# A change to a kernel

A Trainium2 kernel in Tile. Each change is traced through the code before it is run; then its result is given, and at the end why.

## The inputs

From the reference program:

~~~python
D_MODEL = 1024
BATCH = 1
SEQ = 2048
DEPTH = 1
GRID_W = 64
CTX_LEN = 256
EPS = 1e-6
HY_WIDTH = 256
HY_SHORT = 3
HY_ORDER = 2
HY_BANDS = 16
HY_EMB = 1 + 2 * HY_BANDS
HY_HIDDEN = 64
HY_TARGET = 1e-2
HY_FAST_DECAY = 0.3
HY_SLOW_DECAY = 1.5
HY_MIN_DECAY = math.log(HY_TARGET) / HY_SLOW_DECAY
HY_MAX_DECAY = math.log(HY_TARGET) / HY_FAST_DECAY
HY_FILTER_STD = 0.005
HY_COLS = 3 * HY_WIDTH
SSD_HEADS = 8
SSD_HEAD_DIM = 64
SSD_WIDTH = SSD_HEADS * SSD_HEAD_DIM
SSD_GROUPS = 2
SSD_HPG = SSD_HEADS // SSD_GROUPS
SSD_STATE = 128
SSD_CONV = 3
SSD_CHUNK = 128
SSD_XBC = SSD_WIDTH + 2 * SSD_GROUPS * SSD_STATE
SSD_COLS = SSD_WIDTH + SSD_XBC + 2 * SSD_HEADS
ATTN_HEADS = 4
ATTN_KV_HEADS = 2
ATTN_REP = ATTN_HEADS // ATTN_KV_HEADS
ATTN_HEAD_DIM = 64
ATTN_WIDTH = ATTN_HEADS * ATTN_HEAD_DIM
ATTN_KV_WIDTH = ATTN_KV_HEADS * ATTN_HEAD_DIM
ATTN_BLOCK = 128
ROPE_BASE = 10000.0
ATTN_COLS = ATTN_WIDTH + 2 * ATTN_KV_WIDTH
D_IN = HY_COLS + SSD_COLS + ATTN_COLS
~~~

The reference program's inputs, by name, type and shape:

~~~text
x: float32 [1, 2048, 1024]
c: float32 [1, 1024]
ctx: float32 [1, 256, 1024]
c_ctx: float32 [1024]
w_mod: float32 [1, 1024, 6144]
b_mod: float32 [1, 6144]
w_in: float32 [1, 1024, 2832]
hy_conv_w: float32 [1, 3, 768]
hy_conv_b: float32 [1, 768]
hy_ffn_w1: float32 [1, 33, 64]
hy_ffn_b1: float32 [1, 64]
hy_ffn_w2: float32 [1, 64, 64]
hy_ffn_b2: float32 [1, 64]
hy_ffn_w3: float32 [1, 64, 1024]
hy_freq: float32 [1, 64]
hy_bias: float32 [1, 2, 256]
ssd_conv_w: float32 [1, 3, 1024]
ssd_conv_b: float32 [1, 1024]
ssd_dt_bias: float32 [1, 2, 8]
ssd_a_log: float32 [1, 2, 8]
ssd_d: float32 [1, 8]
ssd_norm_w: float32 [1, 512]
attn_q_norm: float32 [1, 64]
attn_k_norm: float32 [1, 64]
w_out: float32 [1, 1024, 1024]
ln1_g: float32 [1, 1024]
ln1_b: float32 [1, 1024]
ffn_w_up: float32 [1, 1024, 5632]
ffn_conv_w: float32 [1, 3, 5632]
ffn_conv_b: float32 [1, 5632]
ffn_w_down: float32 [1, 2816, 1024]
ln2_g: float32 [1, 1024]
ln2_b: float32 [1, 1024]
~~~

## The kernel

This version passes the check below. Parts that the changes do not touch are left out, as marked.

~~~python
import math
from contextlib import ExitStack
import numpy as np
import concourse.bass as bass
import concourse.tile as tile
from concourse import mybir
from concourse.masks import make_identity
F32 = mybir.dt.float32
F32R = mybir.dt.float32r
AF = mybir.ActivationFunctionType
ALU = mybir.AluOpType
AX = mybir.AxisListType
PSUM = bass.MemoryType.PSUM
DRAM = bass.MemoryType.DRAM
P = 128
D = 1024
T = 2048
TC = 256
TT = T + TC
NT = TT // P
# ... lines 21 to 34 left out
def shape_constants():
    f32 = np.float32
    c = {}
    rows = T // 64
# ... lines 39 to 44 left out
    m = np.arange(2 * T)
    pos = np.where(m < T, m, (2 * T - m) % T)
    t = np.linspace(0.0, 1.0, T, dtype=f32)[pos]
    w = (f32(2.0 * math.pi / T) * np.arange(T, dtype=f32)).astype(f32)[pos]
# ... lines 49 to 51 left out
    c["feats"] = feats.T.astype(f32)
    nt = -t.astype(np.float64)
    nt[T] = -1e30
    c["ntime"] = nt.reshape(P, 32).astype(f32)
    lo, hi = math.log(1e-2) / 1.5, math.log(1e-2) / 0.3
    c["delta"] = np.abs(np.linspace(lo, hi, 256, dtype=f32))[None]
# ... lines 58 to 61 left out
    for k1 in range(1, 64):
        th = 2 * np.pi * ((n1 * k1) % P) / P
        fa[:, 2 * k1], fa[:, 2 * k1 + 1] = np.cos(th), -np.sin(th)
# ... lines 65 to 68 left out
    c["idft_a"] = fa.T[:, :64]
    n2 = np.arange(32)[:, None]
    k2 = np.arange(32)[None, :]
    tf = np.zeros((33, P, P))
    ti = np.zeros((33, P, P))
    for og in range(33):
# ... lines 75 to 80 left out
        for e, k in enumerate(ks):
            if k is None:
                continue
            k1, qr, qi = k
            th = 2 * np.pi * ((n2 * (k1 + P * k2)) % 4096) / 4096
            co, si = np.cos(th), np.sin(th)
            g = (1.0 if k1 in (0, 64) else 2.0) / 4096
            re, im = slice(32 * e, 32 * e + 32), slice(64 + 32 * e, 96 + 32 * e)
            r = slice(32 * qr, 32 * qr + 32)
            tf[og, r, re], tf[og, r, im] = co, -si
            ti[og, re, r], ti[og, im, r] = g * co.T, -g * si.T
            if qi is not None:
                r = slice(32 * qi, 32 * qi + 32)
                tf[og, r, re], tf[og, r, im] = si, co
                ti[og, re, r], ti[og, im, r] = g * si.T, g * co.T
    og = [0, 32] + list(range(1, 32))
# ... lines 97 to 108 left out
class SSD:
    def __init__(self, build, pool):
# ... lines 111 to 120 left out
        s.copy(self.identr, build.ident)
        self.neg = []
        for nm in ("neg_u", "neg_l"):
# ... lines 124 to 126 left out
            s.copy(m, f)
# ... lines 128 to 131 left out
        s.copy(self.eye2, f)
        self.selp = t([P, 16, 64], F32R, name="selp")
        v = self.eye2.bitcast(F32).unsqueeze(2).to_broadcast([P, 16, 64])
        s.copy(self.selp, v)
# ... lines 136 to 153 left out
        sh = [P, NT, 16]
        self.acum, self.dec, self.wst, self.lb = (t(sh, F32, name=n) for n in ("acum", "dec", "wst", "lb"))
    def work(self, name, bufs, dt=F32, w=512):
        return self.pool.tile([P, w], dt, name=name, tag=name, bufs=bufs)
    def steps(self, i0, n):
# ... lines 159 to 161 left out
        sh, cs = [P, n, 16], slice(i0, i0 + n)
        def tmp(name):
            return pool.tile([P, 10, 16], F32, name=name, tag=name, bufs=1)[:, :n]
        x, e, u, w, dt = (tmp("sp" + c) for c in "xeuwd")
        tt(out=x, in0=self.b.dt_all[:, cs], in1=self.bias.unsqueeze(1).to_broadcast(sh), op=ALU.add)
# ... lines 167 to 178 left out
        tt(out=da, in0=dt, in1=self.am.unsqueeze(1).to_broadcast(sh), op=ALU.mult)
# ... lines 180 to 184 left out
        acum, wst = self.acum[:, cs], self.wst[:, cs]
        v.tensor_copy(acum, ps)
        tt(out=self.lb[:, cs], in0=u, in1=acum, op=ALU.subtract)
        ps = self.b.psx()[:, :n * 16].rearrange("p (c h) -> p c h", h=16)
        nc.tensor.matmul(ps, lhsT=self.ones, rhs=da, start=True, stop=True)
        s.activation(self.dec[:, cs], ps, AF.Exp)
# ... lines 191 to 206 left out
    def state(self, bt, xw):
        ps = self.b.psx()
        for gi in range(2):
            gs = slice(gi * 256, (gi + 1) * 256)
            self.b.nc.tensor.matmul(ps[:, gs], lhsT=bt[:, gi * P:(gi + 1) * P], rhs=xw[:, gs], start=True, stop=True)
# ... lines 212 to 218 left out
    def advance(self, h, c, d, st):
        t = self.decayed(h, c, d)
        hn = self.work("h", 6)
        self.b.nc.vector.tensor_tensor(out=hn, in0=t, in1=st, op=ALU.add)
# ... lines 223 to 237 left out
    def prefetch(self, sc):
        nc, b = self.b.nc, self.b
        cs = slice(sc * 512, (sc + 1) * 512)
        xs = [self.load_x(4 * sc + i + 2) for i in range(4)]
        bc = []
        for gi in range(2):
            b_, c_ = self.work("bsc", 2), self.work("csc", 3)
            nc.sync.dma_start(b_, b.d_B[gi][:, cs])
            nc.sync.dma_start(c_, b.d_C[gi][:, cs])
            bc.append((b_, c_))
        return xs, bc
    def off_diagonal(self, d, pr, at, hs, c_):
        nc, b = self.b.nc, self.b
        ps = b.psx()
        nc.tensor.matmul(ps, lhsT=self.selp[:, 4 * d + pr], rhs=at, start=True, stop=True)
# ... lines 253 to 255 left out
        for i in range(4):
            nc.tensor.matmul(po[:, i * P:(i + 1) * P], lhsT=hs[i][:, pr * P:(pr + 1) * P],
# ... lines 258 to 260 left out
    def rows(self, sc):
# ... lines 262 to 267 left out
        b.lo(nc.vector, at[32:48], ps[:16], at[0:16])
        return at
    def forward(self, sc):
# ... lines 271 to 274 left out
        cs = slice(sc * 512, (sc + 1) * 512)
# ... lines 276 to 279 left out
        for i in range(4):
# ... lines 281 to 283 left out
            if c0 + i < NT - 1:
                self.hf = self.advance(self.hf, c0 + i, 0, self.state(xs[i][1], xw[0]))
            if c0 + i > 2:
                st = self.work("sb", 2)
                s.copy(st, self.state(xs[i][1], xw[1]))
                s.dma_start(b.d_sb[4 * sc + i], st)
            yield
        mats = {}
        def scores(gi):
            ps = b.psx()
            for i in range(4):
                ks = slice(i * P, (i + 1) * P)
                nc.tensor.matmul(ps[:, ks], lhsT=bc[gi][0][:, ks], rhs=bc[gi][1][:, ks], start=True, stop=True)
            sm = self.work("sm", 2)
            s.copy(sm, ps)
            return sm
        def decays(h):
            ws = []
            for d in range(2):
# ... lines 303 to 308 left out
                for i in range(4):
                    ks = slice(i * P, (i + 1) * P)
# ... lines 311 to 318 left out
        def diagonal(h):
# ... lines 320 to 323 left out
            for i in range(4):
                ks = slice(i * P, (i + 1) * P)
                nc.tensor.matmul(yd[64 * e:64 * e + 64, ks], lhsT=xs[i][0][:, h * 64:(h + 1) * 64],
                                 rhs=mats[h][:, ks], start=True, stop=True)
        def pair(pr):
            xT = self.work("xT", 2)
            nc.sync.dma_start(xT, b.d_xT[pr][:, cs])
            y = self.work("y", 2)
            stt(y, xT, self.dcol[:, pr:pr + 1], yd, op0=ALU.mult, op1=ALU.add)
            ea = self.off_diagonal(0, pr, at, hfs, bc[pr // 2][1])
            g.tensor_tensor(out=y, in0=y, in1=ea, op=ALU.add)
            g.dma_start(b.d_yp[pr][:, cs], y)
# ... lines 336 to 349 left out
    def backward(self):
# ... lines 351 to 354 left out
        def load(sc):
            cs = slice(sc * 512, (sc + 1) * 512)
            cm = [self.work("csc", 3) for _ in range(2)]
            for gi in range(2):
                nc.sync.dma_start(cm[gi], b.d_C[gi][:, cs])
# ... lines 360 to 365 left out
        def load_yz(sc, pr):
            cs = slice(sc * 512, (sc + 1) * 512)
            y, z = self.work("y", 2), self.work("xT", 2)
            nc.sync.dma_start(y, b.d_yp[pr][:, cs])
            nc.sync.dma_start(z, b.d_z[pr][:, cs])
# ... lines 371 to 375 left out
        for sc in range(3, -1, -1):
            cs = slice(sc * 512, (sc + 1) * 512)
# ... lines 378 to 386 left out
            for gi in range(2):
                gated, sqs = [], []
                for pr in (2 * gi, 2 * gi + 1):
                    y, z = yz
                    if sc or pr < 3:
                        yz = load_yz(sc, pr + 1) if pr < 3 else load_yz(sc - 1, 0)
                    ea = self.off_diagonal(1, pr, at, hbs, cm[gi])
# ... lines 394 to 402 left out
                if gi == 1 and sc > 0:
# ... lines 404 to 411 left out
                for pr in (2 * gi, 2 * gi + 1):
                    o = self.work("sb", 2)
                    stt(o, gated[pr % 2], self.nw[:, pr:pr + 1], rn, op0=ALU.mult, op1=ALU.mult)
                    os_.append((pr, o))
                yield
                for pr, o in os_:
                    s.dma_start(b.d_m[2 + pr][:, cs], o)
class Build:
# ... lines 420 to 428 left out
    def lo(self, eng, dst, src, hi):
        eng.tensor_tensor(out=dst, in0=src, in1=hi.bitcast(F32), op=ALU.subtract)
    def transpose(self, out, in_):
        n = in_.shape[0]
        self.nc.tensor.transpose(out=out, in_=in_, identity=self.ident[:n, :n])
    def load_cols(self, pool, dst, src, n):
        nc = self.nc
        rows = pool.tile([n, P], F32, name="lc_rows", tag="lc_rows", bufs=1)
        nc.sync.dma_start(rows, src.rearrange("(n p) -> n p", p=P))
        ps = self.aux()
        self.transpose(ps[:, :n], rows)
        nc.vector.tensor_copy(dst, ps[:, :n])
# ... lines 441 to 446 left out
    def tick(self, n=1):
        self.credit += n * self.rate
        n, self.credit = int(self.credit), self.credit % 1
        while n and self.bg:
            try:
                next(self.bg[0])
                n -= 1
            except StopIteration:
                self.bg.pop(0)
# ... lines 456 to 465 left out
    def finish_chains(self):
        while self.chains:
            self.advance()
            self.tick(2)
    def drain(self):
        self.rate = 1.0
        while self.bg:
            self.tick()
    def run(self, upto=99):
# ... lines 475 to 477 left out
        with ExitStack() as es:
            self.dram = es.enter_context(tc.tile_pool(name="scratch", bufs=1, space=DRAM))
            self.const = es.enter_context(tc.tile_pool(name="const", bufs=1))
            self.scratch()
            self.constants()
            with ExitStack() as e2:
                self.ps_x = e2.enter_context(tc.tile_pool(name="ps_x", bufs=2, space=PSUM))
                self.ps_y = e2.enter_context(tc.tile_pool(name="ps_y", bufs=1, space=PSUM))
                with ExitStack() as e3:
                    self.ps_in = e3.enter_context(tc.tile_pool(name="ps_in", bufs=3, space=PSUM))
                    self.ps_aux = e3.enter_context(tc.tile_pool(name="ps_aux", bufs=2, space=PSUM))
                    self.projections(upto)
                if upto >= 6:
                    self.bg.append(self.load_wout())
                if upto >= 5:
                    self.attention()
                self.drain()
            if upto >= 6:
                self.h2pool = es.enter_context(tc.tile_pool(name="h2", bufs=1))
                self.fwpool = es.enter_context(tc.tile_pool(name="fw", bufs=1))
                self.ps_t = es.enter_context(tc.tile_pool(name="ps_t", bufs=2, space=PSUM))
                self.h2_columns()
                self.outproj()
# ... lines 501 to 513 stand in the diff
        self.d_B = d("d_B", [2, P, T])
        self.d_C = d("d_C", [2, P, T])
        self.d_Bt = d("d_Bt", [NT, P, 256])
        self.d_sb = d("d_sb", [16, P, 512])
        self.d_yp = d("d_yp", [4, P, T])
        self.d_hy = [d(f"d_hy{i}", [P, 16, 256]) for i in range(3)]
        self.d_m = d("d_m", [8, P, T])
        self.d_x1 = [d(f"d_x1_{i}", [P, D]) for i in range(NT - 2)]
        self.d_mod = d("d_mod", [4, D])
        self.d_nm = d("d_nm", [HEADS, T])
        self.d_kx = d("d_kx", [P, 32, 512])
        self.d_ks = d("d_ks", [192, 33, 512])
        self.d_ax = [d(f"d_ax{o}", [P, 32, 256]) for o in range(2)]
        self.d_zx = [d(f"d_zx{o}", [P, 32, 256]) for o in range(2)]
    def constants(self):
        nc, a, c = self.nc, self.a, self.const
        self.ident = c.tile([P, P], F32, name="ident")
        make_identity(nc, self.ident)
        self.dt_all = c.tile([P, NT, 16], F32, name="dt_all")
        self.mhalf = c.tile([P, 8], F32, name="mhalf")
        nc.vector.memset(self.mhalf, -0.5)
        self.s2 = c.tile([P, KD, 2], F32, name="s2")
        self.modc = c.tile([P, 16, 2], F32, name="modc")
    def projections(self, upto):
        tc = self.tc
        right = dict(side="right", reuse_waits="tile")
        hcpool = tc.alloc_tile_pool(name="hc", bufs=1, side="right")
        self.bg.append(self.filters())
        with tc.tile_pool(name="hT", bufs=1) as hpool:
            h = [hpool.tile([P, KD, 1026], F32R, name="h" + e) for e in "hl"]
            self.h = {0: [hcpool.tile([P, KD, TC], F32R, name="hc" + e) for e in "hl"], 1: h, 2: h}
            with tc.tile_pool(name="mod", bufs=2, reuse_waits="tile") as pool:
                self.mod_first(pool)
                self.make_h(pool, 0)
                self.make_h(pool, 1)
            self.conv_weights(hpool)
            with tc.tile_pool(name="ipc", bufs=2, reuse_waits="tile") as pool:
                with tc.tile_pool(name="ipa", bufs=2, reuse_waits="tile") as pa:
                    self.proj_tokens(pa, 0, (0, 1))
                    self.proj_tokens(pa, 1, (0, 1))
                    self.finish_chains()
                self.proj_ssd(pool, (0, 1))
                self.drain()
                hcpool.release()
                self.spool = tc.alloc_tile_pool(name="ssd", bufs=1, **right)
                ssd = SSD(self, self.spool)
                self.bg.append(self.ssd_first(ssd))
                self.rate = SSD_RATE
                self.proj_hyena(pool, 1)
                self.make_h(pool, 2)
                self.proj_ssd(pool, (2,))
                self.proj_hyena(pool, 2)
            with tc.tile_pool(name="ipa", bufs=2, reuse_waits="tile") as pa:
                self.proj_tokens(pa, 0, (2,))
                self.rate = 1.0
                self.bg.append(self.ssd_second(ssd))
                self.proj_tokens(pa, 1, (2,))
# ... lines 571 to 580 left out
        yield from ssd.forward(2)
        yield from ssd.forward(3)
        yield from ssd.backward()
        self.spool.release()
        yield from self.hyena()
    def mod_first(self, pool):
        nc, a, s2 = self.nc, self.a, self.s2
        craw = pool.tile([2, D], F32, name="craw", bufs=1)
        nc.sync.dma_start(craw[0:1, :], a["c"])
        nc.sync.dma_start(craw[1:2, :], a["c_ctx"].rearrange("(o d) -> o d", o=1))
        nc.scalar.activation(craw, craw, AF.Silu)
        ps = self.aux()
        for j in range(KD):
            self.transpose(ps[:, 2 * j:2 * j + 2], craw[:, j * P:(j + 1) * P])
        nc.vector.tensor_copy(s2, ps[:, :2 * KD])
        row = pool.tile([2, 2048], F32, name="modrow", bufs=1)
        nc.sync.dma_start(row, a["b_mod"][0:1, 0:2048].to_broadcast([2, 2048]))
        pm = self.ps_in.tile([P, 512], F32, name="ps_mod", tag="mm")
        for j in range(KD):
            w = pool.tile([P, 2048], F32, name="wmod", bufs=4)
            nc.sync.dma_start(w, a["w_mod"][0, j * P:(j + 1) * P, 0:2048])
            for b in range(4):
                nc.tensor.matmul(pm[32 * b:32 * b + 2], lhsT=s2[:, j, :], rhs=w[:, b * 512:(b + 1) * 512],
                                 start=j == 0, stop=j == KD - 1)
            self.tick()
        for b in range(4):
            bs = slice(b * 512, (b + 1) * 512)
            nc.vector.tensor_tensor(out=row[:, bs], in0=pm[32 * b:32 * b + 2], in1=row[:, bs], op=ALU.add)
        ps = self.aux()
        for j in range(16):
            self.transpose(ps[:, 2 * j:2 * j + 2], row[:, j * P:(j + 1) * P])
        nc.vector.tensor_copy(self.modc[:, 0:8, :], ps[:, 0:16].rearrange("p (j e) -> p j e", e=2))
        nc.vector.tensor_scalar(self.modc[:, 8:16, :], ps[:, 16:32].rearrange("p (j e) -> p j e", e=2),
                                1.0, None, op0=ALU.add)
    def mod_rest(self, pool):
        nc, a, s2 = self.nc, self.a, self.s2
        for v in range(4):
            bm2 = pool.tile([1, D], F32, name="bm2", bufs=1)
            c0 = 2048 + v * D
            nc.sync.dma_start(bm2, a["b_mod"][0:1, c0:c0 + D])
            ps = self.psy()
            for j in range(KD):
                w = pool.tile([P, D], F32, name="wmod2", bufs=2)
                nc.sync.dma_start(w, a["w_mod"][0, j * P:(j + 1) * P, c0:c0 + D])
                for b in range(2):
                    nc.tensor.matmul(ps[32 * b:32 * b + 1], lhsT=s2[:, j, 0:1], rhs=w[:, b * 512:(b + 1) * 512],
                                     start=j == 0, stop=j == KD - 1)
                yield
            for b in range(2):
                bs = slice(b * 512, (b + 1) * 512)
                nc.vector.tensor_tensor(out=bm2[:, bs], in0=ps[32 * b:32 * b + 1], in1=bm2[:, bs], op=ALU.add)
# ... lines 632 to 634 left out
    def make_h(self, pool, blk):
        nc, a = self.nc, self.a
        hh, hl = self.h[blk]
        src = a["ctx"][0] if blk == 0 else a["x"][0]
# ... lines 639 to 647 left out
        for c0, parts in groups:
            xs = []
            for k, (tok, n) in enumerate(parts):
# ... lines 651 to 654 left out
                nc.sync.dma_start(x[:n], src[tok:tok + n, :])
                xs.append((x, n))
            wd = sum(n for _, n in parts)
            for j in range(KD):
# ... lines 659 to 661 left out
                    self.transpose(ps[:, o:o + n], x[:n, j * P:(j + 1) * P])
                    o += n
                tmp = pool.tile([P, 512], F32, name="htmp", tag="tst", bufs=2)
                self.tick()
                nc.scalar.activation(tmp[:, :wd], ps[:, :wd], AF.Identity,
                                     scale=self.modc[:, 8 + j, e:e + 1], bias=self.modc[:, j, e:e + 1])
                cs = slice(c0, c0 + wd)
                if j % 2:
                    nc.scalar.copy(hh[:, j, cs], tmp[:, :wd])
                    self.lo(nc.vector, hl[:, j, cs], tmp[:, :wd], hh[:, j, cs])
                else:
                    nc.vector.tensor_copy(hh[:, j, cs], tmp[:, :wd])
                    self.lo(nc.gpsimd, hl[:, j, cs], tmp[:, :wd], hh[:, j, cs])
    def proj_tokens(self, pool, part, blks):
        nc, a = self.nc, self.a
        w_in = a["w_in"][0]
        nh = 4 if part == 0 else 2
        g = pool.tile([P, 64], F32, name="gqk", tag=f"gqk{part}", bufs=1)
        nc.gpsimd.dma_start(g, a["attn_q_norm" if part == 0 else "attn_k_norm"].to_broadcast([P, 64]))
        if part == 0:
            self.rope = [pool.tile([P, 8, 32], F32, name="r" + e, bufs=1) for e in "cs"]
# ... lines 683 to 688 stand in the diff
            qr = pool.tile([P, 4, 64], F32, name="qr", bufs=4)
            tt(out=qr[:, :nh], in0=s3, in1=s3, op=ALU.mult)
            ss = pool.tile([P, 4], F32, name="ss")
            nc.vector.tensor_reduce(ss[:, :nh], qr[:, :nh], axis=AX.X, op=ALU.add)
            nc.vector.tensor_scalar(ss[:, :nh], ss[:, :nh], 1.0 / 64, EPS, op0=ALU.mult, op1=ALU.add)
            r = pool.tile([P, 4], F32, name="rst", bufs=3)
            gt(out=r[:, :nh], in0=ss[:, :nh], in1=self.mhalf[:, :nh], op=ALU.pow)
            yield
            qn = qr if blk == 0 else pool.tile([P, 4, 64], F32, name="qn", bufs=2)
            tt(out=qn[:, :nh], in0=s3, in1=r[:, :nh].unsqueeze(2).to_broadcast([P, nh, 64]), op=ALU.mult)
            tt(out=qn[:, :nh], in0=qn[:, :nh], in1=g.unsqueeze(1).to_broadcast([P, nh, 64]), op=ALU.mult)
            if blk > 0:
                x1, x2 = qn[:, :nh, 0:32], qn[:, :nh, 32:64]
                cb = rc[:, (i - 2) % 8, :].unsqueeze(1).to_broadcast([P, nh, 32])
                sb = rs[:, (i - 2) % 8, :].unsqueeze(1).to_broadcast([P, nh, 32])
                t1 = pool.tile([P, 4, 32], F32, name="rt1")
                t2 = pool.tile([P, 4, 32], F32, name="rt2")
                gt(out=t2[:, :nh], in0=x1, in1=sb, op=ALU.mult)
                gt(out=qr[:, :nh, 32:64], in0=x2, in1=cb, op=ALU.mult)
                tt(out=t1[:, :nh], in0=x2, in1=sb, op=ALU.mult)
                tt(out=qr[:, :nh, 0:32], in0=x1, in1=cb, op=ALU.mult)
                yield
                tt(out=qr[:, :nh, 0:32], in0=qr[:, :nh, 0:32], in1=t1[:, :nh], op=ALU.subtract)
                tt(out=qr[:, :nh, 32:64], in0=qr[:, :nh, 32:64], in1=t2[:, :nh], op=ALU.add)
            yield
            pt = self.aux()
# ... lines 715 to 727 stand in the diff
        for j in range(KD):
            wf = pool.tile([P, 272], F32, name="waf")
            nc.sync.dma_start(wf[:, :w], w_in[j * P:(j + 1) * P, c0:c0 + w])
            nc.scalar.copy(wh[:, j, :w], wf[:, :w])
            self.lo(nc.vector, wl[:, j, :w], wf[:, :w], wh[:, j, :w])
        for blk in blks:
            hh, hl = self.h[blk]
            tiles = range(2) if blk == 0 else range(8 * blk - 6, 8 * blk + 2)
            base = 2 if blk == 2 else 0
            for n, i in enumerate(tiles):
                ts = slice(base + n * P, base + (n + 1) * P)
                ps = self.ps_in.tile([P, 512], F32, name="ps_a", tag="mm")
                self.mm3(ps[:, :w], [(hh[:, j, ts], hl[:, j, ts], wh[:, j, :w], wl[:, j, :w]) for j in range(KD)])
                self.tick(2)
                raw = pool.tile([P, 272], F32, name="raw", bufs=3)
                nc.scalar.copy(raw[:, :w], ps[:, :w])
                self.advance()
                if part == 0:
                    nc.vector.tensor_copy(self.dt_all[:, i, :], raw[:, 0:16])
                    if blk == 0:
# ... lines 748 to 754 stand in the diff
    def conv_weights(self, pool):
        a = self.a
        self.cw = {}
        for nm, n, wname, bname in (("s", 8, "ssd_conv_w", "ssd_conv_b"), ("h", 6, "hy_conv_w", "hy_conv_b")):
            t = pool.tile([P, 4, n], F32, name="cw" + nm, bufs=1)
            for k in range(3):
                self.load_cols(pool, t[:, k, :], a[wname][0, k], n)
            self.load_cols(pool, t[:, 3, :], a[bname][0], n)
            self.cw[nm] = t
    def load_w(self, pool, c0):
        nc = self.nc
        wf = pool.tile([P, KD, P], F32, name="wf", bufs=1)
        nc.sync.dma_start(wf, self.a["w_in"][0][:, c0:c0 + P].rearrange("(j p) c -> p j c", p=P))
        wh = pool.tile([P, KD, P], F32R, name="wh")
        wl = pool.tile([P, KD, P], F32R, name="wl")
        nc.scalar.copy(wh, wf)
        self.lo(nc.vector, wl, wf, wh)
        return wh, wl
    def proj(self, w, blk, h0, n):
        hh, hl = self.h[blk]
        ps = self.ps_in.tile([P, 512], F32, name="ps_p", tag="mm")
        hs = slice(h0, h0 + n)
        self.mm3(ps[:, :n], [(w[0][:, j], w[1][:, j], hh[:, j, hs], hl[:, j, hs]) for j in range(KD)])
        self.tick()
        return ps[:, :n]
    def proj_u(self, pool, w, blk):
        nc = self.nc
        u = pool.tile([P, 1028], F32, name="u", tag="u")
        if blk == 0:
            nc.vector.memset(u[:, 0:1], 0.0)
            nc.vector.memset(u[:, TC + 1:TC + 2], 0.0)
            nc.scalar.copy(u[:, 1:TC + 1], self.proj(w, 0, 0, TC))
# ... lines 787 to 789 left out
        for c in range(3):
            nc.scalar.copy(u[:, o + 342 * c:o + 342 * (c + 1)], self.proj(w, blk, 342 * c, 342))
        return u, 1 - o
    def proj_ssd(self, pool, blks):
        nc = self.nc
        t = self.cw["s"]
        def conv(blk, j, u, o):
# ... lines 797 to 805 left out
            if blk > 0:
                dst = self.d_xT[j] if j < 4 else self.d_B[j - 4] if j < 6 else self.d_C[j - 6]
                nc.scalar.dma_start(dst[:, 1024 * (blk - 1):1024 * blk], yy)
            if j < 6:
                self.later(lambda: turn(blk, j, y, n // P))
        def turn(blk, j, y, nt):
            c0 = 0 if blk == 0 else 8 * blk - 6
            for b in range(0, nt, 4):
                m = min(4, nt)
                pt = self.aux()
                for i in range(m):
                    self.transpose(pt[:, i * P:(i + 1) * P], y[:, (b + i) * P:(b + i + 1) * P])
                st = pool.tile([P, 512], F32, name="tst", tag="tst", bufs=2).rearrange("p (n c) -> p n c", c=P)
                nc.scalar.copy(st[:, :m], pt[:, :m * P].rearrange("p (n c) -> p n c", c=P))
                dst = self.d_xt[c0 + b:c0 + b + m, :, j * P:(j + 1) * P] if j < 4 else \
                    self.d_Bt[c0 + b:c0 + b + m, :, (j - 4) * P:(j - 3) * P]
                nc.scalar.dma_start(dst.rearrange("n p c -> p n c"), st[:, :m])
# ... lines 823 to 838 left out
    def proj_hyena(self, pool, blk):
        nc = self.nc
        t = self.cw["h"]
        def turn(j, y2):
            yv = y2.rearrange("p (i e) j n -> p i (e j n)", e=2)
            r0 = 64 * (blk - 1)
            for b in range(2):
                pt = self.aux()
                for i in range(4):
                    self.transpose(pt[:, i * P:(i + 1) * P], yv[:, 4 * b + i])
                st = pool.tile([P, 512], F32, name="tst", tag="tst", bufs=2).rearrange("p (n c) -> p n c", c=P)
                nc.scalar.copy(st, pt.rearrange("p (n c) -> p n c", c=P))
                dst = self.d_hy[j // 2][r0:r0 + 64, :, (j % 2) * P:(j % 2 + 1) * P]
                dst = dst.rearrange("p (i e) c -> p e i c", e=2)
                for e in range(2):
                    nc.scalar.dma_start(dst[:, e, 4 * b:4 * b + 4], st[64 * e:64 * e + 64])
# ... lines 855 to 869 left out
    def filters(self):
# ... lines 871 to 876 left out
        h2 = t([P, T], F32, name="fh2")
# ... lines 878 to 885 left out
        for e in range(2):
            es = slice(64 * e, 64 * e + 64)
# ... lines 888 to 899 left out
        def sine(dst, ps, b):
# ... lines 901 to 907 left out
            s.activation(dst, x, AF.Sin)
        h1s = {}
        for step in ((0, 0), (0, 1), (1, 0), (0, 2), (1, 1), (0, 3), (1, 2), (1, 3)):
            layer, b = step
            ps = self.psx()
            if layer == 0:
                f = fts[b % 2]
                for e in range(2):
                    nc.sync.dma_start(f[64 * e:64 * e + 33], a["feats"][:, e * T + b * 512:e * T + (b + 1) * 512])
# ... lines 917 to 923 left out
        st, kts = None, []
        for n2 in range(34):
            if n2 > 1:
# ... lines 927 to 929 left out
                if m % 2 == 0:
                    st = t([P, 2, 512], F32, name="fst", tag="fst", bufs=2)
                s.copy(st[:, m % 2], ps)
                if m % 2 == 1:
                    s.dma_start(self.d_kx[:, m - 1:m + 1], st)
            if n2 < 32:
# ... lines 936 to 940 left out
                kt = t([P, 2, 256], F32, name="kt", tag="kt", bufs=3)
                v.tensor_tensor(out=kt, in0=ps, in1=win.unsqueeze(1).to_broadcast([P, 2, 256]), op=ALU.mult)
                if n2 == 0:
                    v.tensor_tensor(out=kt[0:1], in0=kt[0:1], in1=skip, op=ALU.add)
                kts.append(kt)
# ... lines 946 to 959 left out
        for p0 in range(0, 33, 3):
# ... lines 961 to 963 left out
            st = t([P, 3, 512], F32, name="kst", tag="kst", bufs=2)
            sn = t([P, 3, 512], F32, name="ksn", tag="ksn", bufs=2)
            for i in range(3):
                ps = self.psx()
                nc.tensor.matmul(ps, lhsT=tb[:, i], rhs=ax[:, max(p0 + i - 1, 0) - g0], start=True, stop=True)
                s.copy(st[:, i], ps)
                s.activation(sn[64:128, i], ps[64:128], AF.Copy, scale=-1.0)
                yield
            s.dma_start(self.d_ks[0:128, p0:p0 + 3], st)
# ... lines 973 to 978 left out
    def hyena(self):
# ... lines 980 to 991 left out
        for o in range(2):
            pool = tc.alloc_tile_pool(name="hya", **right)
            st = None
            for n in range(16):
# ... lines 996 to 998 left out
                if n % 4 == 0:
                    st = pool.tile([P, 8, 256], F32, name="hst")
                s.copy(st[:, 2 * (n % 4):2 * (n % 4) + 2], ps)
                if n % 4 == 3:
                    s.dma_start(self.d_ax[o][:, 2 * n - 6:2 * n + 2], st)
# ... lines 1004 to 1008 left out
            oc = slice(o * 256, (o + 1) * 256)
            def load(p0, n):
# ... lines 1011 to 1015 left out
                ax, k1, k2 = (pool.tile([P, 5, 256], F32, name=x) for x in ("ax", "kk1", "kk2"))
                nc.sync.dma_start(ax[:, :ng], axd[:, g0:g0 + ng])
                for e in range(2):
                    nc.sync.dma_start(k1[64 * e:64 * e + 64, :n], self.d_ks[0:64, p0:p0 + n, oc])
                nc.sync.dma_start(k2[:, :n], self.d_ks[64:192, p0:p0 + n, oc])
                return p0, n, g0, ng, tb, ib, ax, k1, k2
            def inverse(p0, g0, ib, q, n, yv, zs):
# ... lines 1023 to 1029 left out
                s.copy(zs[:, go:go + w], pz[:, :256 * w].rearrange("p (i c) -> p i c", c=256))
# ... lines 1031 to 1033 left out
            for ci in range(8):
                p0, n, g0, ng, tb, ib, ax, k1, k2 = nxt
# ... lines 1036 to 1038 left out
                for q in range(0, n, 2):
# ... lines 1040 to 1046 left out
                    qs = slice(q, q + w)
                    tt(out=yv, in0=ps, in1=k1[:, qs], op=ALU.mult)
                    tt(out=yw[64:128], in0=ps[0:64], in1=k2[0:64, qs], op=ALU.mult)
                    tt(out=yw[0:64], in0=ps[64:128], in1=k2[64:128, qs], op=ALU.mult)
# ... lines 1051 to 1068 left out
            def turn(t, l0):
                for h in range(2):
                    pt = self.psx()
                    for l in range(2):
                        self.transpose(pt[:, l * P:(l + 1) * P], t[:, l, h * P:(h + 1) * P])
                    for l in range(2):
                        for e in range(2):
                            s.copy(mh[h][:, e, :, :, l0 + l].rearrange("p n j -> p j n"),
                                   pt[:, l * P + 64 * e:l * P + 64 * e + 64].rearrange("p (j n) -> p j n", j=2))
# ... lines 1078 to 1103 left out
            if o == 1:
                wait()
                for h in range(2):
                    s.dma_start(self.d_m[h], mh[h].rearrange("p a n j l -> p (a n j l)"))
            pool.release()
            yield
        top.release()
    def attention(self):
        tc, nc = self.tc, self.nc
        v, s, g = nc.vector, nc.scalar, nc.gpsimd
        with ExitStack() as es:
            pool = es.enter_context(tc.tile_pool(name="att", bufs=2))
            ps_s = es.enter_context(tc.tile_pool(name="ps_s", bufs=2, space=PSUM))
            ps_o = es.enter_context(tc.tile_pool(name="ps_o", bufs=1, space=PSUM))
            ps_m = es.enter_context(tc.tile_pool(name="ps_m", bufs=2, space=PSUM))
            k1s = [pool.tile([P, TT], F32R, name=f"k1_{i}", bufs=1) for i in range(2)]
            k2s = [pool.tile([P, TT], F32R, name=f"k2_{i}", bufs=1) for i in range(2)]
            vh = pool.tile([P, NT, 2, P], F32R, name="vh", bufs=1)
            vl = pool.tile([P, NT, 2, 64], F32R, name="vl", bufs=1)
            q2s = [pool.tile([P, 512], F32R, name=f"q2_{i}", bufs=1) for i in range(3)]
            for x in q2s:
# ... lines 1125 to 1161 stand in the diff
                for qt in range(4):
                    lq = q1[:, qt * P:(qt + 1) * P]
                    mx = pool.tile([P, 5], F32, name="mx", bufs=3)
                    for b in range(5):
                        w = 512 if b < 4 else 256
                        ps = ps_m.tile([P, 512], F32, name="ps_m", tag="m")
                        nc.tensor.matmul(ps[:, :w], lhsT=lq, rhs=k1[:, b * 512:b * 512 + w], start=True, stop=True)
                        v.tensor_reduce(mx[:, b:b + 1], ps[:, :w], axis=AX.X, op=ALU.max)
                        yield
                    v.tensor_reduce(nm[:, qt:qt + 1], mx, axis=AX.X, op=ALU.max, negate=True)
                yield
                ps = ps_m.tile([P, 512], F32, name="ps_m", tag="m")
                for qt in range(4):
                    self.transpose(ps[0:1, qt * P:(qt + 1) * P], nm[:, qt:qt + 1])
                s.copy(q2[64:65], ps[0:1])
                yield
            def some(gen, n):
                for _ in range(n):
                    if next(gen, gen) is gen:
                        return
            qs = [load_q(0)]
            load_k(0)
            qs.append(load_q(1))
            mp = max_pass(0, *qs[0])
            some(mp, 8)
            load_v()
            some(mp, 99)
            load_k(1)
            fin, yd = None, []
            for n in range(16):
                h, qb = divmod(n, 4)
                gi = h // 2
                q1, q2 = qs[n]
                mp = max_pass(n + 1, *qs[n + 1]) if n < 15 else iter(())
                pv = []
                po = None
                def values(kt, ph, pl):
                    nc.tensor.matmul(po, lhsT=vh[:, kt, gi], rhs=ph, start=kt == 0, stop=False)
                    nc.tensor.matmul(po[0:64], lhsT=vl[:, kt, gi], rhs=ph, start=False, stop=False)
                    nc.tensor.matmul(po, lhsT=vh[:, kt, gi], rhs=pl, start=False, stop=kt == NT - 1)
                for kt in range(NT):
                    ks = slice(kt * P, (kt + 1) * P)
                    ps = ps_s.tile([P, 512], F32, name="ps_s", tag="s")
                    nc.tensor.matmul(ps, lhsT=k1s[gi][:, ks], rhs=q1, start=True, stop=False)
                    nc.tensor.matmul(ps, lhsT=k2s[gi][:, ks], rhs=q2, start=False, stop=True)
                    pf = pool.tile([P, 512], F32, name="pf", bufs=3)
                    s.activation(pf, ps, AF.Exp, scale=0.125)
# ... lines 1209 to 1215 stand in the diff
                    pv.append((kt, ph, pl))
                    some(mp, 1 if kt % 4 else 2)
                    if kt == 1:
                        if fin:
                            fin()
                        po = ps_o.tile([P, 512], F32, name="ps_o", tag="o")
                    if n == 15 and kt == 8 and not self.bg:
                        self.m0 = self.load_m(0)
                    if kt == 8 and n < 14:
                        qs.append(load_q(n + 2))
                    if len(pv) > 3:
                        values(*pv.pop(0))
                    self.tick()
                some(mp, 99)
                for x in pv:
                    values(*x)
                def fin(po=po, h=h, qb=qb):
                    e = slice(64 * (qb % 2), 64 * (qb % 2) + 64)
                    if qb % 2 == 0:
                        yd[:] = [pool.tile([P, 512], F32, name=x, bufs=1) for x in ("yq", "den")]
                    s.copy(yd[1][e], po[64:128])
                    s.copy(yd[0][e], po[0:64])
                    if qb % 2 == 0:
# ... lines 1239 to 1242 left out
                    r0 = 64 * (h % 2)
                    for i in range(2):
                        q0 = (qb - 1 + i) * 512
                        g.dma_start(self.d_m[6 + h // 2, r0:r0 + 64, q0:q0 + 512], yq[64 * i:64 * i + 64])
            fin()
    def load_wout(self):
        tc, nc, a = self.tc, self.nc, self.a
        self.wopool = tc.alloc_tile_pool(name="wo", bufs=1, side="right", reuse_waits="tile")
        self.wo = [self.wopool.tile([P, KD, D], F32R, name="wo" + e) for e in "hl"]
        for j in range(KD):
# ... lines 1253 to 1255 left out
            nc.scalar.copy(self.wo[0][:, j], wf)
            self.lo(nc.vector, self.wo[1][:, j], wf, self.wo[0][:, j])
            yield
    def bc_row(self, pool, src, name):
        t = pool.tile([P, D], F32, name=name, bufs=1)
        self.nc.sync.dma_start(t, src.to_broadcast([P, D]))
        return t
    def norm(self, pool, r, gam, bet, dst, eng):
        nc, v = self.nc, self.nc.vector
        st = pool.tile([P, 2, 6], F32, name="bst")
        for b in range(2):
            v.bn_stats(st[:, b], r[:, b * 512:(b + 1) * 512])
        mv = pool.tile([P, 2], F32, name="bmv")
        v.bn_aggr(mv, st)
# ... lines 1270 to 1273 left out
        v.tensor_scalar(dst, r, mv[:, 0:1], rs, op0=ALU.subtract, op1=ALU.mult)
        eng.tensor_tensor(out=dst, in0=dst, in1=gam, op=ALU.mult)
        eng.tensor_tensor(out=dst, in0=dst, in1=bet, op=ALU.add)
    def h2_tile(self, pool, x1, n, c0):
        nc, s, g = self.nc, self.nc.scalar, self.nc.gpsimd
        hh, hl = self.h2
        tmp = pool.tile([P, KD, P], F32, name="h2t", bufs=1)
        for b in range(2):
            pt = self.ps_t.tile([P, 512], F32, name="ps_h2", tag="t")
            for j in range(4):
                self.transpose(pt[:, j * P:j * P + n], x1[:, (4 * b + j) * P:(4 * b + j + 1) * P])
            for j in range(4):
                k = 4 * b + j
                if j % 2:
                    s.activation(tmp[:, k, :n], pt[:, j * P:j * P + n], AF.Identity,
                                 scale=self.mc[:, 1, k:k + 1], bias=self.mc[:, 0, k:k + 1])
                else:
                    nc.vector.tensor_scalar(tmp[:, k, :n], pt[:, j * P:j * P + n], self.mc[:, 1, k:k + 1],
                                            self.mc[:, 0, k:k + 1], op0=ALU.mult, op1=ALU.add)
        s.copy(hh[:, :, c0:c0 + n], tmp[:, :, :n])
        self.lo(nc.gpsimd, hl[:, :, c0:c0 + n], tmp[:, :, :n], hh[:, :, c0:c0 + n])
    def load_m(self, i):
# ... lines 1296 to 1300 left out
        self.nc.scalar.copy(mh, mf)
        self.lo(self.nc.vector, ml, mf, mh)
        return mh, ml
    def outproj(self):
        tc, nc, a = self.tc, self.nc, self.a
        v, s = nc.vector, nc.scalar
        with ExitStack() as es:
# ... lines 1308 to 1318 left out
            for i in range(NT - 2):
                ts = slice(i * P, (i + 1) * P)
# ... lines 1321 to 1324 left out
                for b in range(2):
                    bs = slice(b * 512, (b + 1) * 512)
                    ps = ps_p.tile([P, 512], F32, name="ps_op", tag="op")
                    self.mm3(ps, [(mh[:, j], ml[:, j], wh[:, j, bs], wl[:, j, bs]) for j in range(KD)])
                    v.tensor_tensor(out=r[:, bs], in0=ps, in1=g1[:, bs], op=ALU.mult)
# ... lines 1330 to 1346 left out
    def h2_columns(self):
        self.h2 = [self.h2pool.tile([P, KD, 770], F32R, name="h2" + e) for e in "hl"]
# ... lines 1349 to 1351 left out
    def load_wf(self, ct):
# ... lines 1353 to 1356 left out
        if ct < 44:
            src = self.a["ffn_w_up"][0][:, ct * P:(ct + 1) * P].rearrange("(j p) c -> p j c", p=P)
        else:
            src = self.a["ffn_w_down"][0, (ct - 44) * P:(ct - 43) * P, :].rearrange("p (j c) -> p j c", c=P)
        nc.sync.dma_start(wf, src)
        wh = pool.tile([P, KD, P], F32R, name="wfh", bufs=4)
        wl = pool.tile([P, KD, P], F32R, name="wfl", bufs=4)
        nc.scalar.copy(wh, wf)
        self.lo(nc.vector, wl, wf, wh)
        self.wq[ct] = (wh, wl)
        return wh, wl
    def ffn(self):
# ... lines 1369 to 1372 left out
        hh, hl = self.h2
        with ExitStack() as es:
# ... lines 1375 to 1386 left out
            def up(ct, n):
# ... lines 1388 to 1391 left out
                for c0, cn in ((0, half), (half, n2 - half)):
                    ps = ps_u.tile([P, 512], F32, name="ps_u", tag="u")
                    self.mm3(ps[:, :cn], [(w[0][:, j], w[1][:, j], hh[:, j, c0:c0 + cn], hl[:, j, c0:c0 + cn])
                                          for j in range(KD)])
                    s.copy(u[:, c0:c0 + cn], ps[:, :cn])
# ... lines 1397 to 1402 left out
            def gate(ct, n):
# ... lines 1404 to 1410 left out
                self.lo(v, gl, yv, gh)
                return gh, gl
            def down_tile(c0, gs, ws, i):
                ts = slice(i * P, (i + 1) * P)
                for b in range(2):
                    bs = slice(b * 512, (b + 1) * 512)
                    ps = ps_d.tile([P, 512], F32, name="ps_d", tag="d")
                    self.mm3(ps, [(gs[k][0][:, ts], gs[k][1][:, ts], ws[k][0][:, bs], ws[k][1][:, bs])
                                  for k in range(2)])
                    if c0 == 0:
                        v.tensor_copy(acc[i][:, bs], ps)
                    else:
                        v.tensor_tensor(out=acc[i][:, bs], in0=ps, in1=acc[i][:, bs], op=ALU.add)
# ... lines 1424 to 1436 left out
            for bi, (t0, n) in enumerate(blocks):
# ... lines 1438 to 1459 left out
                if nxt:
                    tok = nxt[0] + nxt[1]
                    if tok < T:
# ... lines 1463 to 1479 left out
def kernel(**inputs):
# ... lines 1481 to 1486 left out
    aps = {n[3:]: nc.dram_tensor(n, x.shape, mybir.dt.from_np(x.dtype), kind="ExternalInput").ap()
           for n, x in arrays.items()}
    out = nc.dram_tensor("out_0", (1, T, D), F32, kind="ExternalOutput").ap()
# ... lines 1490 to 1493 left out
~~~

## The check

Each version is built for the chip and then run in the instruction-level simulator with its race detector on. The run must end, and the outputs must be finite and agree with the reference within bounds. A version can fail by a data race, a semaphore race, a deadlock, NaN or inf, wrong values, a read of memory that it has not written, or a refusal by the build. The simulator fills memory that was never written with NaN and refuses most reads of bytes that still belong to an earlier tile. Tile gives a tile its slot at its first write; tiles of one tag take their slots in the order in which the code first writes them, while other ready work may be reordered; a deadlock over slots is found when the kernel is built.

## Change 1, to the kernel above

~~~diff
--- before.py
+++ after.py
@@ -501,13 +501,13 @@
                 self.wopool.release()
                 if upto >= 7:
                     self.ffn()
-    def dt_(self, name, shape):
-        return self.dram.tile(list(shape), F32, name=name, tag=name)
+    def dt_(self, name, shape, dt=F32):
+        return self.dram.tile(list(shape), dt, name=name, tag=name)
     def scratch(self):
         d = self.dt_
-        self.d_qT = [d(f"d_qT{i}", [P, T]) for i in range(2)]
-        self.d_kT = d("d_kT", [P, TT])
-        self.d_v = d("d_v", [NT, P, P])
+        self.d_q = [[d(f"d_q{e}{i}", [P, T], F32R) for e in "hl"] for i in range(2)]
+        self.d_k = [d(f"d_k{e}", [P, TT], F32R) for e in "hl"]
+        self.d_v = [d(f"d_v{e}", [NT, P, P], F32R) for e in "hl"]
         self.d_xT = d("d_xT", [4, P, T])
         self.d_z = d("d_z", [4, P, T])
         self.d_xt = d("d_xt", [NT, P, 512])
@@ -683,6 +683,12 @@
             for t, n in zip(self.rope, ("rope_c", "rope_s")):
                 nc.gpsimd.dma_start(t, a[n][:, 8 * blks[-1] - 8:8 * blks[-1]])
         rc, rs = self.rope
+        def split(x):
+            n = x.shape[1]
+            sh, sl = (pool.tile([P, 256], F32R, name="qs" + e)[:, :n] for e in "hl")
+            nc.scalar.copy(sh, x)
+            self.lo(nc.vector, sl, x, sh)
+            return sh, sl
         def chain(i, blk, src):
             tt, gt = nc.vector.tensor_tensor, nc.gpsimd.tensor_tensor
             s3 = src.rearrange("p (h d) -> p h d", d=64)
@@ -715,13 +721,13 @@
             for pr in range(nh // 2):
                 self.transpose(pt[:, pr * P:(pr + 1) * P],
                                qr[:, 2 * pr:2 * pr + 2, :].rearrange("p h d -> p (h d)"))
-            st = pool.tile([P, 256], F32, name="qst")
-            nc.scalar.copy(st[:, :nh * 64], pt[:, :nh * 64])
-            if part == 1:
-                nc.scalar.dma_start(self.d_kT[:, i * P:(i + 1) * P], st[:, :P])
-            else:
-                for pr in range(2):
-                    nc.scalar.dma_start(self.d_qT[pr][:, (i - 2) * P:(i - 1) * P], st[:, pr * P:(pr + 1) * P])
+            sp = split(pt[:, :nh * 64])
+            for e in range(2):
+                if part == 1:
+                    nc.scalar.dma_start(self.d_k[e][:, i * P:(i + 1) * P], sp[e])
+                else:
+                    for pr in range(2):
+                        nc.scalar.dma_start(self.d_q[pr][e][:, (i - 2) * P:(i - 1) * P], sp[e][:, pr * P:(pr + 1) * P])
         c0, w = ((DT0, 272), (Q0 + 256, 256))[part]
         wh = pool.tile([P, KD, 272], F32R, name="wah", bufs=1)
         wl = pool.tile([P, KD, 272], F32R, name="wal", bufs=1)
@@ -748,7 +754,8 @@
                         continue
                     src = raw[:, 16:272]
                 else:
-                    nc.scalar.dma_start(self.d_v[i], raw[:, 128:256])
+                    for dst, x in zip(self.d_v, split(raw[:, 128:256])):
+                        nc.scalar.dma_start(dst[i], x)
                     src = raw[:, 0:128]
                 self.chains.append(chain(i, blk, src))
                 next(self.chains[-1])
@@ -1125,37 +1132,27 @@
                 g.memset(x.bitcast(F32), 0.0)
             def load_q(n):
                 h, qb = divmod(n, 4)
-                r0 = 64 * (h % 2)
-                qd = pool.tile([P, 512], F32, name="qd", bufs=1)
-                for e in range(2):
-                    nc.sync.dma_start(qd[64 * e:64 * e + 64],
-                                      self.d_qT[h // 2][r0:r0 + 64, qb * 512:(qb + 1) * 512])
+                r, cs = slice(64 * (h % 2), 64 * (h % 2) + 64), slice(qb * 512, (qb + 1) * 512)
                 q1 = pool.tile([P, 512], F32R, name="q1", bufs=3)
                 q2 = q2s[n % 3]
-                v.tensor_copy(q1, qd)
-                v.tensor_copy(q2[0:64], q1[0:64].bitcast(F32))
-                self.lo(v, q1[64:128], qd[64:128], q1[64:128])
+                qh, ql = self.d_q[h // 2]
+                nc.sync.dma_start(q1[0:64], qh[r, cs])
+                nc.sync.dma_start(q1[64:128], ql[r, cs])
+                nc.sync.dma_start(q2[0:64], qh[r, cs])
                 return q1, q2
             def load_k(gi):
                 k1, k2 = k1s[gi], k2s[gi]
                 g.memset(k2[64:128].bitcast(F32), 0.0)
                 g.memset(k2[64:65].bitcast(F32), 1.0)
-                for c in range(0, TT, 512):
-                    cs = slice(c, min(c + 512, TT))
-                    kd = pool.tile([P, 512], F32, name="kd", tag="kvd")[:, :cs.stop - c]
-                    for e in range(2):
-                        nc.sync.dma_start(kd[64 * e:64 * e + 64], self.d_kT[64 * gi:64 * gi + 64, cs])
-                    v.tensor_copy(k1[:, cs], kd)
-                    self.lo(v, k2[0:64, cs], kd[0:64], k1[0:64, cs])
+                r = slice(64 * gi, 64 * gi + 64)
+                nc.sync.dma_start(k1[0:64], self.d_k[0][r])
+                nc.sync.dma_start(k1[64:128], self.d_k[0][r])
+                nc.sync.dma_start(k2[0:64], self.d_k[1][r])
             def load_v():
-                g.memset(vh.bitcast(F32), 1.0)
-                for b in range(0, NT, 4):
-                    bs = slice(b, min(b + 4, NT))
-                    vf = pool.tile([P, 512], F32, name="vf", tag="kvd").rearrange("p (n h d) -> p n h d", h=2, d=64)
-                    vf = vf[:, :bs.stop - b]
-                    nc.sync.dma_start(vf.rearrange("p n h d -> p n (h d)"), self.d_v[bs].rearrange("n p c -> p n c"))
-                    v.tensor_copy(vh[:, bs, :, 0:64], vf)
-                    self.lo(v, vl[:, bs], vf, vh[:, bs, :, 0:64])
+                g.memset(vh[:, :, :, 64:128].bitcast(F32), 1.0)
+                for gi in range(2):
+                    for t, src in ((vh, self.d_v[0]), (vl, self.d_v[1])):
+                        nc.sync.dma_start(t[:, :, gi, 0:64], src[:, :, 64 * gi:64 * gi + 64].rearrange("n p c -> p n c"))
             def max_pass(n, q1, q2):
                 k1 = k1s[n // 8]
                 nm = pool.tile([P, 4], F32, name="nm")
@@ -1209,7 +1206,7 @@
                     ph = pool.tile([P, 512], F32R, name="ph", bufs=5)
                     pl = pool.tile([P, 512], F32R, name="pl", bufs=5)
                     s.copy(ph, pf)
-                    if kt % 2:
+                    if kt % 3:
                         self.lo(nc.gpsimd, pl, pf, ph)
                     else:
                         self.lo(v, pl, pf, ph)
~~~

### Trace

1. The diff, hunk by hunk.
 - `dt_` gains `dt=F32`. `d_qT`, `d_kT` and `d_v` become F32R DRAM tiles: `d_q[i][e]` [P,T], `d_k[e]` [P,TT], `d_v[e]` [NT,P,P].
 - `split(x)` is new: tiles `qsh` and `qsl`, F32R [P,256], in the `ipa` pool (bufs 2). ScalarE rounds and VectorE subtracts.
 - The chain's tail replaces `qst` by `split(pt[:, :nh * 64])` and stores hi and lo from the scalar queue.
 - The v store becomes two scalar-queue stores of `split(raw[:, 128:256])`.
 - `load_q` drops `qd` and makes three sync DMAs into F32R `q1` and `q2`.
 - `load_k` drops `kd` and makes three sync DMAs into `k1` and `k2`.
 - `load_v` drops `vf`, narrows the memset to columns 64:128, and makes four sync DMAs into `vh` and `vl`.
 - `kt % 2` becomes `kt % 3` for the engine that computes `pl`.

2. Names and shapes. Every visible reader of `d_qT`, `d_kT` and the old `d_v` lies in `load_q`, `load_k` and `load_v`, all rewritten. `dt_` passes `dt` positionally from `d(..., F32R)`. For part 0, nh = 4 and `pt[:, :256]` gives n = 256; for part 1, nh = 2 and n = 128. `raw[:, 128:256]` gives n = 128. Each `[:, :n]` fits the 256-wide tile.

3. `split` on its engines. `nc.scalar.copy(sh, x)` reads PSUM or SBUF and writes SBUF. `self.lo(nc.vector, sl, x, sh)` has in0 = `x` and in1 = `sh.bitcast(F32)`. With `x` in PSUM there is a single PSUM input, so the rule of at most one PSUM tensor input for a VectorE instruction holds. Could the two engines read the bank of `pt` at once? The subtraction reads `sh`, which the copy writes, so the reads are ordered.

4. Slots of `qsh` and `qsl`. In part 1 both the v path and the chain draw from them. For i = 0: the v split takes slot 0 and its stores are traced at once. A later k split takes slot 1, and the next use returns to slot 0 after the stores have released it. No generator holds a pair across a `yield`, because `sp` is created and stored after the last one. No cycle over slots arises.

5. Layout of the values. Before, `q1` held hi in rows 0:64 and lo in rows 64:128, and `q2[0:64]` held hi. The three new DMAs give the same: `qh[r, cs]`, `ql[r, cs]`, `qh[r, cs]`. For n = 0, r = 0:64 and cs = 0:512. For n = 7, h = 1, r = 64:128 and cs = 1536:2048. For n = 15, h = 3, so `self.d_q[1]`, r = 64:128. Row 64 of `q2` is still written by `s.copy(q2[64:65], ps[0:1])`. `q2s[n % 3]` is reused after three blocks: `load_q(n + 2)` at n = 1 writes q2s[0], last read by the matmuls of block 0, traced earlier, so Tile holds the DMA for them.

6. `load_k`: `k1[0:64]` and `k1[64:128]` both get hi for group gi and `k2[0:64]` gets lo, all over 2304 columns. Rows 64:128 of `k2` stay with the memsets. This equals the old content, since `kd` held two copies. Each side is 64 by 2304.

7. `load_v`: could part of `vh` stay unwritten? `values` reads `vh[:, kt, gi]`, 128 columns. Columns 0:64 come from the DMA for gi = 0 and 1, and columns 64:128 from the memset. `vl[:, :, gi, 0:64]` covers its whole width. Destination [128,18,64] matches `src` rearranged from [18,128,64]. Runs are 256 bytes: 128·18 = 2304 in all, about 144 per engine over 16, far under 65,535.

8. The `kt % 3` change: for kt = 0, 3, …, 15 VectorE makes `pl`; the other 12 go to GpSimd. Both read the SBUF tiles `pf` and `ph` and write SBUF `pl`, so no PSUM operand reaches GpSimd. Only the balance changes.

9. Are the new operands legal for their queues? The stores `nc.scalar.dma_start(self.d_k[e][:, i * P:(i + 1) * P], sp[e])`, the `d_q` stores, and `nc.scalar.dma_start(dst[i], x)` all have an F32R destination in DRAM and an F32R source in SBUF. The loads `nc.sync.dma_start(q1[0:64], qh[r, cs])`, `k1[0:64]`, `k2[0:64]` and `t[:, :, gi, 0:64]` likewise have F32R destinations. The dtypes look equal, which suggests a plain copy.

10. The Trainium skill's DMA page (DMA: Bandwidth & Descriptors) answers otherwise. A float32r source is read as float32, so a DMA with a float32r destination always counts as a cast. A cast in a DMA is available only from GpSimd's software descriptor generation, and the page says that this split is enforced at build time. Scalar and sync queues are the hardware path. None of the new endpoints is bitcast to F32, though `bitcast(F32)` is used elsewhere for memsets and in `lo`.

11. Does the printed code before the change already do such a DMA? `load_w` loads F32 `wf` and makes `wh` by `nc.scalar.copy`. The old `load_q` loaded F32 `qd`, and the old `load_k` and `load_v` loaded F32 `kd` and `vf`. `split`'s F32R results were formerly the F32 `qst`, stored to F32 DRAM. The printed DMAs with visible dtypes therefore all target F32. Some F32R tiles are created on unprinted lines, and nothing is concluded from those.

12. Which is met first? `proj_tokens(pa, 0, (0, 1))` with blk 1 advances a chain to its tail and traces `nc.scalar.dma_start(self.d_q[pr][e]..., sp[e]...)`. Its destination is float32r on a hardware queue. This is met on every schedule, while the kernel is being built.

13. Space: `qst` at 2 × 1 KiB becomes two tags of 2 × 1 KiB, 2 KiB more per partition in `ipa`. The attention pool loses `qd` and `kvd`. The total cannot be formed from printed lines, and the growth is small.

14. Weighing. Values, coverage and slots of the rewritten path close. The one open fault is certain rather than schedule-dependent: float32r destinations on the scalar and sync queues are casts that only GpSimd may issue. The forecast is that the build refuses the kernel at the first `d_q` store, before any simulation.

Verdict before the run: the build refuses it (chance of passing: 10 in 100).

### Result

The version was refused by the build.

~~~text
ValueError: only gpsimd can initiate dmas that cast (dtypes that differ, or float32r to float32r), but attempted to cast in_=AP(tensor=Tile(name='qsh_1363', shape=VecI64([128, 256]), dtype=dt.float32r, base_partition=0, manual_sbuf_range=None, manual_base_name=None, donated_from=None), offset=0, ap=[[256, 128], [1, 128]], const_val=None, runtime_checks=(), dep_tracking_offset=None) to out=AP(tensor=Tile(name='d_qh0_60', shape=VecI64([128, 2048]), dtype=dt.float32r, base_partition=0, manual_sbuf_range=None, manual_base_name=None, donated_from=None), offset=0, ap=[[2048, 128], [1, 128]], const_val=None, runtime_checks=(), dep_tracking_offset=None)
  line 552, in projections: self.proj_tokens(pa, 0, (0, 1))
  line 750, in proj_tokens: self.advance()
  line 465, in advance: self.chains = [c for c in self.chains if next(c, done) is not done]
  line 730, in chain: nc.scalar.dma_start(self.d_q[pr][e][:, (i - 2) * P:(i - 1) * P], sp[e][:, pr * P:(pr + 1) * P])
~~~

## Trying a fix

Steps 10 and 12 found it: the message's `qsh_1363` and `d_qh0_60`, both float32r, meet on line 730's scalar queue. Stores need F32 views and F32 scratch; loads, still casting, need GpSimd. The `d_k` and `d_v` stores and all `load_*` DMAs need the same.

~~~diff
--- before.py
+++ after.py
@@ -502,11 +502,11 @@
                 if upto >= 7:
                     self.ffn()
-    def dt_(self, name, shape, dt=F32):
-        return self.dram.tile(list(shape), dt, name=name, tag=name)
+    def dt_(self, name, shape):
+        return self.dram.tile(list(shape), F32, name=name, tag=name)
     def scratch(self):
         d = self.dt_
-        self.d_q = [[d(f"d_q{e}{i}", [P, T], F32R) for e in "hl"] for i in range(2)]
-        self.d_k = [d(f"d_k{e}", [P, TT], F32R) for e in "hl"]
-        self.d_v = [d(f"d_v{e}", [NT, P, P], F32R) for e in "hl"]
+        self.d_q = [[d(f"d_q{e}{i}", [P, T]) for e in "hl"] for i in range(2)]
+        self.d_k = [d(f"d_k{e}", [P, TT]) for e in "hl"]
+        self.d_v = [d(f"d_v{e}", [NT, P, P]) for e in "hl"]
         self.d_xT = d("d_xT", [4, P, T])
         self.d_z = d("d_z", [4, P, T])
@@ -689,5 +689,5 @@
             nc.scalar.copy(sh, x)
             self.lo(nc.vector, sl, x, sh)
-            return sh, sl
+            return sh.bitcast(F32), sl.bitcast(F32)
         def chain(i, blk, src):
             tt, gt = nc.vector.tensor_tensor, nc.gpsimd.tensor_tensor
@@ -1137,7 +1137,7 @@
                 q2 = q2s[n % 3]
                 qh, ql = self.d_q[h // 2]
-                nc.sync.dma_start(q1[0:64], qh[r, cs])
-                nc.sync.dma_start(q1[64:128], ql[r, cs])
-                nc.sync.dma_start(q2[0:64], qh[r, cs])
+                g.dma_start(q1[0:64], qh[r, cs])
+                g.dma_start(q1[64:128], ql[r, cs])
+                g.dma_start(q2[0:64], qh[r, cs])
                 return q1, q2
             def load_k(gi):
@@ -1146,12 +1146,12 @@
                 g.memset(k2[64:65].bitcast(F32), 1.0)
                 r = slice(64 * gi, 64 * gi + 64)
-                nc.sync.dma_start(k1[0:64], self.d_k[0][r])
-                nc.sync.dma_start(k1[64:128], self.d_k[0][r])
-                nc.sync.dma_start(k2[0:64], self.d_k[1][r])
+                g.dma_start(k1[0:64], self.d_k[0][r])
+                g.dma_start(k1[64:128], self.d_k[0][r])
+                g.dma_start(k2[0:64], self.d_k[1][r])
             def load_v():
                 g.memset(vh[:, :, :, 64:128].bitcast(F32), 1.0)
                 for gi in range(2):
                     for t, src in ((vh, self.d_v[0]), (vl, self.d_v[1])):
-                        nc.sync.dma_start(t[:, :, gi, 0:64], src[:, :, 64 * gi:64 * gi + 64].rearrange("n p c -> p n c"))
+                        g.dma_start(t[:, :, gi, 0:64], src[:, :, 64 * gi:64 * gi + 64].rearrange("n p c -> p n c"))
             def max_pass(n, q1, q2):
                 k1 = k1s[n // 8]
~~~

The stores become F32 to F32 on the scalar queue, and every load with a float32r destination goes to GpSimd, which may cast. The values were rounded before the store, so rounding again should leave them. New risk lies in the Pool queue: 2304 runs in each `load_v` DMA, and its order beside the background work. SBUF space, never reached in the refused build, could still fail. Passing is likelier than not. Chance of passing: 73 in 100.

The patched version was refused by the build.

~~~text
ValueError: Not enough space for pool "ipa" with 36.96875 kb per partition, max_allocated=0 in MemoryType.SB. There was 35.625 kb per partition left
  Pool allocated at kernel.py:551
  line 1488, in kernel: Build(tc, aps, out).run()
  line 478, in run: with ExitStack() as es:
~~~

### A second try, on top of the first

The cast refusal is gone; it hid a space fault. Pool `ipa`, line 551, wants 36.96875 KiB with 35.625 left, 1.34375 short. The sum: `wah` and `wal` 17, `qr` 4, `raw` 3.1875, `waf` 2.125, `rope`, `qn` and `rt1`/`rt2` 2 each, `gqk0` and `gqk1` 0.5, `ss` and `rst` 0.15625 when padded, `qsh` and `qsl` 4. `split` set it off: two tags of two 1 KiB slots, where `qst` took 2 KiB. Step 13 called that growth small. A repair must free 1.34375 KiB; one slot per tag frees 2. It suffices because each pair is stored before another is made, so a later split merely waits for those stores. Shrinking `raw` or `qr` would touch tiles that chains hold across yields.

~~~diff
--- before.py
+++ after.py
@@ -686,5 +686,5 @@
         def split(x):
             n = x.shape[1]
-            sh, sl = (pool.tile([P, 256], F32R, name="qs" + e)[:, :n] for e in "hl")
+            sh, sl = (pool.tile([P, 256], F32R, name="qs" + e, bufs=1)[:, :n] for e in "hl")
             nc.scalar.copy(sh, x)
             self.lo(nc.vector, sl, x, sh)
~~~

`ipa` falls to 34.96875 KiB, the size it had with `qst`, so it fits 35.625 at line 551 and should fit again for the later `ipa`. With one slot each, a split's writes wait for stores that precede them in program order, so no cycle arises. What remains untried is the attention path: GpSimd loads into float32r tiles and their runs. Its pool shrinks, because `qd` and `kvd` are gone. Passing is the likelier outcome. Chance of passing: 80 in 100.

The patched version passed the check.

The run confirms both repairs together; it did not test each hunk alone, and the patched version was not run on a chip. The patch cures both faults. It gives up the sync queue for these loads and the second slot of `qsh` and `qsl`. "Stores need F32 views and F32 scratch" is too strong, since GpSimd may also start a store that casts; the loads need GpSimd only while their destinations stay float32r. "all `load_*` DMAs" is false: `load_w` and `load_cols` fill F32 tiles.

## Why change 1 failed

Two rules decide the case. The first is in the message, and the Trainium skill's DMA page agrees: a DMA with a float32r destination casts, whatever its source, and only GpSimd may start it. Before the change the q, k and v DMAs joined F32 to F32, and an engine made the F32R tiles afterwards. The second is the builder's: a pool's tags, each times its slots, must fit the space left. `qst`, one tag, kept `ipa` within it.

On a chip. The build refuses this version, so no program exists and nothing reaches a chip.

The trace in hindsight. Step 10 decided the first fault, and step 12 named the store. The second lay in step 13, which counted 2 KiB of growth rightly and dismissed it. Its "The total cannot be formed from printed lines" is false for `ipa`, whose own sum is printed; only the space left had to come from the build. Step 14's "The one open fault" is therefore false.

Step 4 is false in "A later k split takes slot 1". Both parts share the `qsh` tag. The v split of i = 0 is followed by the splits of q chain 8, v of i = 1 and q chain 9, and then by the k split of i = 0. That is four allocations on, so with two slots taken in turn it gets the v split's own slot. The conclusion that no cycle over slots arises does not depend on it, and the patched version built with one slot per tag.

Step 11's "`split`'s F32R results were formerly the F32 `qst`" holds for q and k only: v was stored straight from `raw`. Its conclusion stands, since `raw` is F32 too.

The counts of 144 runs per engine and 12 GpSimd trips recount correctly. The first result settles the doubt of step 9. The rewritten layouts and the `kt % 3` split ran in the patched version, which passed.

To carry over. When a change makes the destination of a DMA float32r, check the issuing queue: a float32r source does not make it a plain copy, so either GpSimd starts it or both sides are float32 or viewed as float32. When a change makes a pool grow, sum its tags times their slots before calling the growth small.
